# A change to a kernel

A Trainium2 kernel in raw Bass. Each change is traced through the code before it is run; then its result is given, and at the end why.

## The inputs

From the reference program:

~~~python
D_MODEL = 1024
BATCH = 1
SEQ = 512
DEPTH = 2
DEC_BATCH = 8
DEC_SEQ = 1
PAST_LEN = 4096
PAGE_SIZE = 128
N_META = 16
N_MIXERS = 2
N_RET_LAYERS = (DEPTH + 1) // 2
N_CONV_LAYERS = DEPTH // 2
RET_HEADS = 4
RET_DK = D_MODEL // RET_HEADS
RET_DV = 2 * RET_DK
RET_VDIM = RET_HEADS * RET_DV
RET_IN = 2 * D_MODEL + 2 * RET_VDIM
RET_CHUNK = 128
ROPE_BASE = 10000.0
CONV_DIM = D_MODEL
CONV_WIDTH = 3
D_FF = 2816
FFN_CONV_WIDTH = 3
NORM_EPS = 1e-6
GN_EPS = 1e-6
kernel_name = "retnet_shortconv_convffn_decoder_step"
_drawn_inputs = setup_inputs
def setup_inputs(seed: int = 0) -> dict:
    key = jax.random.key(seed)
    ks = jax.random.split(key, 20)
    nrm = jax.random.normal
    f32 = jnp.float32
    return {
        "x_prompt": nrm(ks[0], (BATCH, SEQ, D_MODEL), f32),
        "x_sample": nrm(ks[1], (DEC_BATCH, DEC_SEQ, D_MODEL), f32),
        "state_ret": 0.05 * nrm(ks[2], (N_RET_LAYERS, DEC_BATCH, RET_HEADS, RET_DK, RET_DV), f32),
        "state_conv": nrm(ks[3], (N_CONV_LAYERS, DEC_BATCH, CONV_WIDTH - 1, CONV_DIM), f32),
        "state_ffn": nrm(ks[4], (DEPTH, DEC_BATCH, FFN_CONV_WIDTH - 1, D_FF), f32),
        "meta_tokens": nrm(ks[5], (N_META, D_MODEL), f32),
        "norm_mix": 1.0 + 0.05 * nrm(ks[6], (DEPTH, D_MODEL), f32),
        "norm_ffn": 1.0 + 0.05 * nrm(ks[7], (DEPTH, D_MODEL), f32),
        "norm_final": 1.0 + 0.05 * nrm(ks[8], (D_MODEL,), f32),
        "w_ret_in": nrm(ks[9], (N_RET_LAYERS, D_MODEL, RET_IN), f32) * D_MODEL ** -0.5,
        "w_ret_out": nrm(ks[10], (N_RET_LAYERS, RET_VDIM, D_MODEL), f32) * RET_VDIM ** -0.5,
        "w_sc_in": nrm(ks[11], (N_CONV_LAYERS, D_MODEL, 3 * CONV_DIM), f32) * D_MODEL ** -0.5,
        "w_sc_conv": nrm(ks[12], (N_CONV_LAYERS, CONV_WIDTH, CONV_DIM), f32) * CONV_WIDTH ** -0.5,
        "w_sc_out": nrm(ks[13], (N_CONV_LAYERS, CONV_DIM, D_MODEL), f32) * CONV_DIM ** -0.5,
        "w_ffn_in": nrm(ks[14], (DEPTH, D_MODEL, 2 * D_FF), f32) * D_MODEL ** -0.5,
        "w_ffn_conv": nrm(ks[15], (DEPTH, FFN_CONV_WIDTH, D_FF), f32) * FFN_CONV_WIDTH ** -0.5,
        "b_ffn_conv": 0.02 * nrm(ks[16], (DEPTH, D_FF), f32),
        "w_ffn_out": nrm(ks[17], (DEPTH, D_FF, D_MODEL), f32) * D_FF ** -0.5,
    }
def setup_inputs(seed=0):
    import zlib
    import numpy as np
    out = dict(_drawn_inputs(seed))
    spreads = {}
    factors = {'b_ffn_conv': 3.849}
    for name, (base, spread) in spreads.items():
        noise = np.random.default_rng([zlib.crc32(name.encode()), seed]).standard_normal(out[name].shape)
        drawn = base * np.exp(spread * noise) if base else spread * noise
        out[name] = __import__('jax').numpy.asarray(drawn.astype(out[name].dtype))
    for name, factor in factors.items():
        out[name] = (out[name] * factor).astype(out[name].dtype)
    return out
~~~

## The kernel

This version passes the check below. Parts that the changes do not touch are left out, as marked.

~~~python
from contextlib import ExitStack
import numpy as np
import concourse.bass as bass
from concourse import mybir
F32 = mybir.dt.float32
F32R = mybir.dt.float32r
ACT = mybir.ActivationFunctionType
ALU = mybir.AluOpType
P = 128
D = 1024
KD = D // P
N_META, SEQ, NB = 16, 512, 8
TP = N_META + SEQ
T = TP + NB
HEADS, DK, DV = 4, 256, 512
VDIM = HEADS * DV
DFF = 2816
JF = DFF // P
# ... lines 19 to 31 left out
N_SC = T - 12
UNIT = 1024
NR, NS = 2, 4
U_HEAD = 16
U_FFN_IN = [HEADS * U_HEAD, HEADS * U_HEAD + 44 + 22 + 24 + 8]
U_FFN_OUT = [u + 44 for u in U_FFN_IN]
U_SC_IN = U_FFN_OUT[0] + 22
# ... lines 39 to 45 stand in the diff
DOWN = PAIR_A + PAIR_B
XW_RET = X_SETUP + 8 * HEADS
XW_FFN = [XW_RET + 8, XW_RET + 24]
XW_SC = XW_RET + 16
N_CONST = 9
# ... lines 51 to 62 left out
def build(nc, io):
    ctx = ExitStack()
    def sem(name):
        return ctx.enter_context(nc.semaphore(name))
    def sb(name, shape, dt=F32, scope=ctx):
        return scope.enter_context(nc.sbuf_tensor(name, shape, dt))
    with ctx:
        X = sb("x_res", [P, KD, T])
        with ExitStack() as s0:
            YT = sb("y_t", [P, KD, 520], scope=s0)
# ... lines 73 to 77 left out
        with ExitStack() as s8:
            KMH = sb("mid_state_hi", [P, 2 * DV], F32R, scope=s8)
            KML = sb("mid_state_lo", [P, 2 * DV], F32R, scope=s8)
# ... lines 81 to 83 left out
        CF = sb("ffn_consts", [P, JF, FF_ROWS])
# ... lines 85 to 96 left out
        VSCR = nc.dram_tensor("v_scratch", (NB, DV), F32, kind="Internal").ap()
        with ExitStack() as s1:
            SQ = sb("x_squares", [P, KD, T], scope=s1)
        with ExitStack() as s2:
            with ExitStack() as s3:
                VH = sb("v_rows_hi", [P, 4, DV], F32R, scope=s3)
                VL = sb("v_rows_lo", [P, 4, DV], F32R, scope=s3)
            ZRH = sb("ret_z_hi", [P, 4, N_RET], F32R, scope=s2)
            ZRL = sb("ret_z_lo", [P, 4, N_RET], F32R, scope=s2)
            S = sb("states", [P, NB, 2 * DV], scope=s2)
            O = sb("q_k_or_out", [P, 4, T], scope=s2)
            Q, K = O[:, 0:2, :], O[:, 2:4, :]
            with ExitStack() as s6:
                V = sb("v_rows", [P, 5, DV], scope=s6)
                PR = sb("scores", [P, PCOL[4]], scope=s6)
                VS = sb("v_tail_stack", [P, DV], F32R, scope=s6)
            VB = sb("v_bcast", [P, NB, DV], scope=s2)
            KT = sb("k_tail_stack", [P, DK], F32R, scope=s2)
            with ExitStack() as s7:
                KNH = sb("k_rows_hi", [P, 4, DK], F32R, scope=s7)
                KNL = sb("k_rows_lo", [P, 4, DK], F32R, scope=s7)
            G = sb("gate", [P, 4 * N_RET], scope=s2)
            KV = G[:, 0:2 * DV]
            SE = sb("scores_end", [P, 24], scope=s2)
            SS = sb("scores_end_stack", [P, 24], F32R, scope=s2)
            SH = sb("sample_rows_hi", [P, DV], F32R, scope=s2)
            QG = sb("dec_q", [P, 2, NB], scope=s2)
            ONE_OF = sb("sample_ones", [P, 2, TILE], scope=s2)
            KD8 = sb("dec_k", [P, 2, NB], scope=s2)
            DEC = sb("decay", [P, DEC_ALL], scope=s2)
            QLH = sb("late_q_hi", [P, 2, N_LATE + NB], F32R, scope=s2)
            QLL = sb("late_q_lo", [P, 2, N_LATE + NB], F32R, scope=s2)
            COS = sb("cos_r", [P, T], scope=s2)
# ... lines 130 to 138 stand in the diff
        const_in, ffn_in, tab_in = sem("const_in"), sem("ffn_in"), sem("tab_in")
        x_in = [sem(f"x_in{k}") for k in range(KD)]
        raw_in = [sem(f"raw_in{r}") for r in range(NR)]
        dec_in = sem("dec_in")
        s_in = [sem(f"s_in{b}") for b in range(NB)]
        s_out = [sem(f"s_out{b}") for b in range(NB)]
        v_sent, kv_sent, copied, sent = (
            sem("v_sent"), sem("kv_sent"), sem("copied"), sem("sent"))
        vb_in = [sem(f"vb_in{half}") for half in range(2)]
# ... lines 148 to 155 left out
        h_tail, tail_read, v_tail = sem("h_tail"), sem("v_tail_raw_read"), sem("v_tail")
# ... lines 157 to 159 left out
        vs_base, ss_set, ss_hi, ss_lo = sem("stack_sample_rows"), sem("scores_end_ones"), sem("scores_end_hi"), sem("scores_end_lo")
# ... lines 161 to 163 left out
        inner_done = sem("inner_done")
# ... lines 165 to 168 left out
        v_ready, kn_ready, kv_ready = sem("v_ready"), sem("kn_ready"), sem("kv_ready")
# ... lines 170 to 176 left out
        h_lo, ss_sum, r_ready, rn_ready = sem("h_lo_ready"), sem("ss_sum"), sem("r_ready"), sem("rn_ready")
        rope, qm_ready, p_ready, s_upd = sem("rope"), sem("qm_ready"), sem("p_ready"), sem("s_upd")
        o_sum, o_cent, o_sum2 = sem("o_sum"), sem("o_cent"), sem("o_sum2")
        g_rs, g_lin, z_mul, z_lo = sem("g_rs"), sem("g_lin"), sem("z_mul"), sem("ret_z_lo_ready")
# ... lines 181 to 183 left out
        ys_out, ys_sent = sem("ys_out"), sem("ys_sent")
# ... lines 185 to 204 left out
        w_all = io["w_units"]
        block = ctx.enter_context(nc.Block())
        @block.gpsimd
        def _(pool):
# ... lines 209 to 223 left out
            pool.memset(SEEDT[:, 4:5], 0.0).then_inc(sc_read, SEED)
            pool.memset(ONE_OF[:], 0.0).then_inc(const_ready, 1)
            pool.memset(KT[:].bitcast(F32), 0.0).then_inc(const_ready, 1)
            pool.memset(QLH[:, :, N_LATE:].bitcast(F32), 0.0).then_inc(const_ready, 1)
            pool.memset(QLL[:, :, N_LATE:].bitcast(F32), 0.0).then_inc(const_ready, 1)
# ... lines 229 to 262 stand in the diff
                need = m * i + (c + 1)
                sp.wait_ge(hi_ready, need)
                sp.wait_ge(lo_ready, need)
                if c == U_SC_IN + 4:
                    sp.sem_inc(head_stored, 1)
                src = w_all[bass.ds(m * i + c, 1)].rearrange("o p n -> (o p) n")
                sp.dma_start(RAW[:, c % NR, :], src).then_inc(raw_in[c % NR], 16)
            def in_heads(h, n):
                if 6 <= n <= 9:
                    sp.wait_ge(tail_read, 4 * h + (n - 5))
# ... lines 273 to 278 stand in the diff
            sp.dma_start(RAW[:, 0, 512:], w_all[0, :, 512:]).then_inc(raw_in[0], 16)
            x_tile(2)
            x_tile(3)
            in_heads(0, 1)
            for k in range(4, KD):
                x_tile(k)
            in_heads(0, 2)
            sp.dma_start(COS[:], io["cos"]).then_inc(tab_in, 16)
            sp.dma_start(SIN[:], io["sin"]).then_inc(tab_in, 16)
            in_heads(0, 3)
            sp.dma_start(CD[:], io["model_consts"]).then_inc(const_in, 16)
            sp.dma_start(CF[:], io["ffn_consts"]).then_inc(ffn_in, 16)
            def ffn_in_unit(l, i, n):
                load(U_FFN_IN[l] + 4 * i + n)
            def next_unit(h, n):
                if h < HEADS - 1:
# ... lines 295 to 324 stand in the diff
                    load(U_FFN_OUT[l] + n)
                    if n == 4:
                        sp.wait_ge(gf_kept, JF * (l + 1))
                        sp.dma_start(io["ffn_last"][l], GF[l][:].rearrange("p t j -> p (t j)")).then_inc(sent, 16)
            ffn_units(0)
            with sp.Fori(0, 4) as i:
# ... lines 331 to 334 left out
            sp.wait_ge(gc_kept, KD)
            sp.dma_start(io["conv_last"], GC[:].rearrange("p t j -> p (t j)")).then_inc(sent, 16)
            ffn_units(1)
            for b in range(4):
                sp.wait_ge(rows_dve, FIN_ROWS[b])
                sp.wait_ge(rows_act, FIN_ROWS[b])
                sp.dma_start(io["y_prompt"][0, P * b:P * (b + 1), :], YN[:, b, :]).then_inc(sent, 16)
            sp.wait_ge(copied, 48)
            sp.wait_ge(sent, 16 * (4 + 2 + 1))
            sp.wait_ge(ys_sent, 16)
        @block.tensor
        def _(pe):
            mm = pe.matmul
            def three(s, w, lhs, xh, xl, first, last):
                wh, wl = lhs
                for n, (a, b) in enumerate(((wh, xh), (wh, xl), (wl, xh))):
                    lo = 0
                    for half, at, n_col in spans(w):
                        out = mm(PS[:, 2 * s + half, at:at + n_col], a, b[:, lo:lo + n_col],
                                 start=first and n == 0, stop=last and n == 2)
# ... lines 355 to 380 left out
            def norm_statistic(norm, x_all, n):
                pe.wait_ge(ss_sum, 7 * (norm + 1))
                pe.wait_ge(x_written, x_all)
                statistic(3, MEAN_D, TMP[:, 2, 0:n], n // 2).then_inc(stat_done, 1)
            def first_qk():
# ... lines 386 to 398 left out
                for k in range(1, KD):
                    if k == 1:
                        pe.wait_ge(part_lo, 2)
                    elif k % 4 in (0, 2):
# ... lines 403 to 410 left out
                pe.wait_ge(ss_sum, 7)
# ... lines 412 to 420 left out
            def head(h, first, last):
# ... lines 422 to 435 left out
                def samples(b0):
# ... lines 437 to 443 left out
                for n in range(4, 8):
                    if n > 5:
                        samples(4 * (n - 6))
# ... lines 447 to 506 left out
                def early_values(dt):
                    for j in range(2):
                        m0, mn = BLK[j]
                        q0 = max(m0, C_RET)
                        mm(PS[:, 2 * INNER[dt], CUT + q0:2 * CUT], V[0:mn, j, dt * P:(dt + 1) * P],
# ... lines 512 to 514 left out
                    pe.wait_ge(mid_lo, 2 * h + e + 1)
                    km = slice(e * DV + dt * P, e * DV + (dt + 1) * P)
                    for q, (k, c) in enumerate(((KMH, QLH), (KMH, QLL), (KML, QLH))):
                        mm(PS[:, 2 * INNER[dt] + 1, 0:N_LATE + NB], k[:, km], c[:, e, :], start=e == 0 and q == 0, stop=False)
                def late_values(dt):
                    at = 2 * INNER[dt] + 1
# ... lines 521 to 535 stand in the diff
                        pe.wait_ge(kv_sum, h + 1)
                    if dt == 3:
                        pe.wait_ge(o_ready, 4 * h + 1)
                    early_values(dt)
                    for e in range(2):
                        mid_queries(dt, e)
                    late_values(dt).then_inc(inner_done, 1)
# ... lines 543 to 577 left out
                for p, kks in ((0, (0, 1)), (1, (0, 1)), (0, (2, 3)), (1, (2, 3)), (2, (0, 1, 2, 3)), (3, (0, 1, 2, 3))):
# ... lines 579 to 585 left out
                    for kk in kks:
                        if p == 0:
                            pe.wait_ge(z_lo, 4 * h + (kk + 1))
# ... lines 589 to 592 left out
            for h in range(HEADS):
                head(h, h == 0, h == HEADS - 1)
            def ffn(l, norm):
# ... lines 596 to 599 left out
                def body(i, first):
                    if first:
                        pe.wait_ge(x_written, x_all - 2)
                        pair_of_k(c0, PAIR_A, u0, w, h_ready=8 * norm, between=lambda: norm_statistic(norm, x_all, n_in))
                        pe.wait_ge(rstd, norm + 1)
                    else:
                        pe.wait_ge(up_read, 2 * i + (JF * l + SEED))
                        pair_of_k(c0, PAIR_A, u0, w, 4, i)
                        pe.wait_ge(gate_read, 2 * i + JF * l)
                    pair_of_k(c0 + 4, PAIR_B, u0 + 2, wo, 4, i)
                body(0, True)
                with pe.Fori(1, JF // 2) as i:
                    body(i, False)
                parts = ((0, 256, 256), (1, 0, 264)) if l == 1 else spans(wo)
                def down(t, c, j, kk, only=None):
                    at = kk * 512 + t * P
                    wh, wl = WH[:, c % NS, at:at + P], WL[:, c % NS, at:at + P]
                    for q, (a, z) in enumerate(((wh, ZH), (wh, ZL), (wl, ZH))):
                        lo = 0
                        for half, to, n_col in parts:
                            if only in (None, half):
                                out = mm(PS[:, 2 * DOWN[t] + half, to:to + n_col], a, z[:, j, lo:lo + n_col],
                                         start=j == 0 and q == 0, stop=j == JF - 1 and q == 2)
                            lo += n_col
                    return out
                for n in range(22 if l == 0 else 20):
# ... lines 626 to 631 left out
                    for kk, t in order:
                        j = 2 * v + kk
                        if g == 0 and t == 0:
                            pe.wait_ge(ff_lo, JF * l + 8 * l + j + 1)
                        if j == 0:
                            if g == 1:
                                pe.wait_ge(x_written, XW_FFN[l] - 8 + t + 1)
                            elif t == 0:
                                pe.wait_ge(up_read, JF * (l + 1) + SEED)
                            elif t >= 2:
                                pe.wait_ge(gate_read, JF * (l + 1) + t - 3)
# ... lines 643 to 648 left out
            def final(down):
# ... lines 650 to 658 left out
                def row_squares(tile, half, first=False, last=False):
                    for b in (2 * half, 2 * half + 1):
                        out = mm(PS[:, FIN_STAT[half], 300 + b:301 + b], TMP[:, tile, b * P:b * P + P], MEAN_D[:, 0:1],
                                 start=first and b == 2 * half, stop=last and b == 2 * half + 1)
                    return out
                def sample_squares(tile, first=False, last=False):
                    return mm(PS[:, FIN_STAT[2], 308:316], MEAN_D[:], TMP[:, tile, SEQ:SEQ + NB], start=first, stop=last)
# ... lines 666 to 671 left out
                for t in finish(1):
                    if t == 0:
# ... lines 674 to 677 left out
                        row_squares(FIN_SQ[3], 0, last=True).then_inc(fin_stat, 1)
# ... lines 679 to 693 left out
                row_squares(FIN_SQ[3], 1, last=True).then_inc(fin_stat, 1)
# ... lines 695 to 704 left out
                sample_squares(FIN_SQ[3], last=True).then_inc(fin_stat, 1)
            ffn(0, 1)
            w = N_SC // 2
            def sc_body(i, first):
                for pair in range(2):
                    for which in range(3):
                        slots = PAIRS[(pair + which) % 2]
                        n = pair * 6 + which * 2
                        if first and n == 0:
                            pe.wait_ge(x_written, XW_FFN[0] - 2)
                            pair_of_k(12, slots, U_SC_IN, w, h_ready=16,
                                      between=lambda: norm_statistic(2, XW_FFN[0], N_SC))
# ... lines 717 to 722 left out
            with pe.Fori(1, 2) as i:
                sc_body(i, False)
            for n in range(8):
# ... lines 726 to 734 left out
                for kk in range(4):
                    k = 4 * half + kk
                    if pair == 0:
                        pe.wait_ge(ff_lo, JF + k + 1)
                    for e in range(2):
                        out = three(slots[e], w, lhs_pair(c, kk, e), ZH[:, k, :], ZL[:, k, :], k == 0, k == KD - 1)
# ... lines 741 to 743 left out
        def _(act):
            fn = act.activation
            act.dma_start(MIX[:], io["mix_gain"].rearrange("p k o -> p (k o)")).then_inc(mix_in, 16)
# ... lines 747 to 751 left out
            def norm_tile(k, norm, c, n, g):
# ... lines 753 to 756 left out
                if k >= 2:
                    act.wait_ge(ss_sum, 7 * norm + k - 1)
# ... lines 759 to 804 left out
            def outer(h, b):
                if b == 0:
                    act.wait_ge(z_mul, 8 * h + 8)
                if b in (0, NB // 2):
                    act.wait_ge(vb_in[b // (NB // 2)], 16 * h + 16)
                if b >= 2:
                    act.wait_ge(s_upd, 8 * h + (b - 1))
                for e in range(2):
                    at = (b % 2) * 1024 + e * DV
                    fn(G[:, at:at + DV], VB[:, b, :], ACT.Copy, scale=KD8[:, e, b:b + 1]).then_inc(samp_kv, 1)
            def head(h, first, last):
                def fold(b0):
# ... lines 817 to 819 left out
                    for c in range(4):
                        act.wait_ge(s_in[b0 + c], 16 * h + 16)
                        fn(FOLD[:, c, :], S[:, b0 + c, 0:DV], ACT.Copy, scale=QG[:, 0, b0 + c:b0 + c + 1]).then_inc(fold_some, 1)
# ... lines 823 to 838 left out
                for b in range(4):
# ... lines 840 to 843 left out
                    fn(V[:, b, :], PS[:, 2 + b, :], ACT.Copy, scale=RN[:, b:b + 1]).then_inc(v_ready, 1)
# ... lines 845 to 856 left out
                act.wait_ge(v_tail, 4 * h + 4)
                act.wait_ge(vs_base, h + 1)
                for at in (0, 32):
                    fn(VS[at:at + 24, :], V[0:24, 4, :], ACT.Copy).then_inc(vs_hi, 1)
                act.wait_ge(p_ready, 5 * h + 5)
                act.wait_ge(ss_set, 1)
                for at in (0, 64):
                    fn(SS[at:at + 24, :], SE[0:24, :], ACT.Copy).then_inc(ss_hi, 1)
# ... lines 865 to 875 left out
                for dt in range(4):
                    act.wait_ge(inner_done, 4 * h + (dt + 1))
# ... lines 878 to 880 left out
                act.wait_ge(kv_sent, 16 * h + 16)
# ... lines 882 to 899 left out
                silu(3)
                z_round(2)
                z_round(3)
                split_hi(10 + NS, U_HEAD, h)
                split_hi(11 + NS, U_HEAD, h)
# ... lines 905 to 912 stand in the diff
                            norm_tile(k, 1, C_RET, N_RET, D_FFN)
                if last:
                    split_hi(15 + NS, U_HEAD, h)
            for h in range(HEADS):
                head(h, h == 0, h == HEADS - 1)
# ... lines 918 to 931 stand in the diff
                        j = 2 * i + t
                        fn(TMP[:, 2 + t, 0:n_out - NB], TMP[:, t, 2:n_out - 6], ACT.Identity,
                           bias=CF[:, bass.ds(j, 1), FF_BIAS + l], scale=CF[:, bass.ds(j, 1), FF_CONV + 3 * l]).then_inc(conv_some, 1)
                        fn(TMP[:, 2 + t, n_out - NB:n_out], CF[:, bass.ds(j, 1), 16 * l:16 * l + NB].rearrange("p o b -> p (o b)"),
                           ACT.Copy).then_inc(conv_some, 1)
                    split_hi(u0 + 2 + NS, 4, i)
                    for t in range(2):
# ... lines 939 to 953 stand in the diff
                    if m % 11 == 10 and (g is not None or m == 10):
                        for k in range(4 * (m // 11), 4 * (m // 11) + 4):
                            act.wait_ge(x_written, XW_FFN[l] - 8 + k + 1)
                            norm_tile(k, norm_no, c, n, g)
                    c_u = U_FFN_OUT[l] + m + NS
# ... lines 959 to 961 left out
            down_norm(0, 2, 12, N_SC, D_MIX + 1)
            def sc_body(i, first):
                for pair in range(2):
                    for n in range(4):
                        split_hi(U_SC_IN + NS + 6 * pair + n, 12, i)
                        if first and pair == 0 and n == 0:
                            act.wait_ge(stat_done, 3)
                            root(3, N_SC // 2, halves(R[:, 12:]), rstd)
                    for t in range(2):
                        j = 4 * i + 2 * pair + t
                        act.wait_ge(sc_read, 12 * i + (SEED + 6 * pair + 3 + t))
                        fn(TMP[:, 2 + t, 2:N_SC - NB], TMP[:, t, 0:N_SC - NB - 2], ACT.Copy,
                           scale=CD[:, bass.ds(j, 1), D_CONV]).then_inc(conv_some, 1)
                        fn(TMP[:, 2 + t, N_SC - NB:N_SC], CD[:, bass.ds(j, 1), D_STATE:D_STATE + NB].rearrange("p o b -> p (o b)"),
# ... lines 976 to 978 left out
                    for t in range(2):
                        act.wait_ge(sc_read, 12 * i + (SEED + 6 * pair + 5 + t))
                        fn(ZH[:, bass.ds(4 * i + 2 * pair + t, 1), :].rearrange("p o n -> p (o n)"), TMP[:, 2 + t, 0:N_SC],
                           ACT.Copy).then_inc(ff_hi, 1)
            sc_body(0, True)
            with act.Fori(1, 2) as i:
# ... lines 985 to 994 left out
            def fin_square(half, t):
                c0, c1 = (FIN_A, FIN_B)[half]
                act.wait_ge(fin_x, 4 * half + t + 1)
                if half == 0 and t < 2:
                    act.wait_ge(ss_sum, 31)
# ... lines 1000 to 1021 left out
            act.wait_ge(fin_stat, 2)
            fn(RN[:, 2:4], PS[:, FIN_STAT[1], 302:304], ACT.Sqrt, bias=EPST[:]).then_inc(fin_root, 1)
            act.wait_ge(fin_rn, 2)
            act.wait_ge(fin_t, 6)
            fin_rows(2, 1, 3)
            act.wait_ge(fin_t, 8)
# ... lines 1028 to 1033 stand in the diff
            def split_lo(c, m=0, i=0):
                dve.wait_ge(hi_ready, m * i + (NR + c + 1))
                tt(WL[:, c % NS, :], RAW[:, c % NR, :], WH[:, c % NS, :].bitcast(F32), ALU.subtract).then_inc(lo_ready, 1)
            def norm_tile(k, norm, c, n, g):
                if g is not None:
# ... lines 1039 to 1042 left out
                if k == 1:
                    tt(TMP[:, 2, 0:n], TMP[:, 0, 0:n], TMP[:, 1, 0:n], ALU.add).then_inc(ss_sum, 1)
                elif k > 1:
                    dve.wait_ge(ss_sum, 7 * norm + k - 1)
                    tt(TMP[:, 2, 0:n], TMP[:, 2, 0:n], TMP[:, k % 2, 0:n], ALU.add).then_inc(ss_sum, 1)
# ... lines 1048 to 1057 left out
            def sum_x(k):
                dve.wait_ge(h_sq, k + 1)
                if k > 1:
                    dve.wait_ge(ss_sum, k - 1)
                tt(TMP[:, 2, :], SQ[:, 0, :] if k == 1 else TMP[:, 2, :], SQ[:, k, :], ALU.add).then_inc(ss_sum, 1)
# ... lines 1063 to 1092 left out
            def prepare(dst, s0, s1, w0, w1, bias, n):
# ... lines 1094 to 1096 left out
                c = G[:, JF * NB:(JF + n) * NB].rearrange("p (j b) -> p j b", b=NB)
# ... lines 1098 to 1106 left out
            def prepare_all():
                dve.wait_ge(ffn_in, 16)
                for l in range(2):
                    st = CF[:, :, 16 * l:16 * l + 16].rearrange("p j (b r) -> p j r b", r=2)
                    w0 = FF_CONV + 3 * l
                    prepare(CF[:, :, 16 * l:16 * l + NB], st[:, :, 0, :], st[:, :, 1, :], CF[:, :, w0:w0 + 1],
                            CF[:, :, w0 + 1:w0 + 2], CF[:, :, FF_BIAS + l:FF_BIAS + l + 1], JF)
# ... lines 1114 to 1127 left out
            def update(h, b):
                dve.wait_ge(samp_kv, 16 * h + (2 * b + 2))
                at = (b % 2) * 1024
                stt(S[:, b, :], S[:, b, :], DEC[:, DEC_STATE:DEC_STATE + 1], G[:, at:at + 1024], ALU.mult, ALU.add).then_inc(s_upd, 1)
            def head(h, first, last):
# ... lines 1133 to 1164 left out
                def fold(b0):
                    for c in range(4):
                        b = b0 + c
                        dve.wait_ge(fold_some, NB * h + b + 1)
                        stt(FOLD[:, c, :], S[:, b, DV:], QG[:, 1, b:b + 1], FOLD[:, c, :], ALU.mult, ALU.add).then_inc(fold_ready, 1)
# ... lines 1170 to 1185 left out
                for c in range(4):
                    dve.tensor_copy(V[0:24, 4, c * P:(c + 1) * P], VT[TILE * c:TILE * c + 24, :]).then_inc(v_tail, 1)
                dve.wait_ge(rn_ready, 2)
                for b in range(4):
                    dve.wait_ge(v_ready, 5 * h + b + 2)
                    dve.wait_ge(v_hi, 4 * h + b + 1)
                    tt(VL[:, b, :], V[:, b, :], VH[:, b, :].bitcast(F32), ALU.subtract).then_inc(v_lo, 1)
                    if b < 2:
                        dve.wait_ge(v_tail, 4 * h + 4)
# ... lines 1195 to 1204 left out
                tt(PR[:, C_RET:PCOL[1]], PS[:, 2, C_RET:CUT], DEC[:, C_RET:CUT], ALU.mult).then_inc(p_ready, 1)
# ... lines 1206 to 1208 left out
                tt(PR[:, PCOL[1]:PCOL[2]], PS[:, 4, 0:P], DEC[:, 0:P], ALU.mult).then_inc(p_ready, 1)
                tt(PR[:, PCOL[2]:PCOL[3]], PS[:, 5, 0:N_LATE], DEC[:, 0:N_LATE], ALU.mult).then_inc(p_ready, 1)
                dve.wait_ge(score_done, 3 * h + 3)
                tt(PR[:, PCOL[3]:PCOL[4]], PS[:, 0, 0:144], DEC[:, 0:144], ALU.mult).then_inc(p_ready, 1)
                tt(SE[0:24, :], PS[0:24, 0, 144:168], DEC[0:24, DEC_TAIL:DEC_TAIL + 24], ALU.mult).then_inc(p_ready, 1)
# ... lines 1214 to 1217 left out
                tt(VS[64:88, :], V[0:24, 4, :], VS[0:24, :].bitcast(F32), ALU.subtract).then_inc(vs_lo, 1)
# ... lines 1219 to 1223 left out
                dve.wait_ge(ss_hi, 2 * h + 2)
                tt(SS[32:56, :], SE[0:24, :], SS[0:24, :].bitcast(F32), ALU.subtract).then_inc(ss_lo, 1)
# ... lines 1226 to 1238 left out
                tt(KV, PS[:, 6:8, :].rearrange("p e v -> p (e v)"), KMH[:].bitcast(F32), ALU.add).then_inc(kv_sum, 1)
                dve.wait_ge(kv_sum, h + 1)
                tt(KV, KV, KML[:].bitcast(F32), ALU.add).then_inc(kv_ready, 1)
# ... lines 1242 to 1263 left out
                def z_rest(dt):
                    dve.wait_ge(z_hi, 4 * h + (dt + 1))
                    tt(ZRL[:, dt, :], O[:, dt, C_RET:], ZRH[:, dt, :].bitcast(F32), ALU.subtract).then_inc(z_lo, 1)
                dve.wait_ge(unit_done, U_HEAD * h + (NS + 10))
                dve.wait_ge(kv_sent, 16 * h + 16)
# ... lines 1269 to 1292 left out
                for p in range(4):
                    dve.wait_ge(unit_done, U_HEAD * h + (NS + 13 + p))
                    for e in range(2):
                        x = halves(X[:, 2 * p + e, C_RET:])
                        tt(x, x, slot(PAIRS[p % 2][e], N_RET // 2), ALU.add).then_inc(x_written, 1)
                    if not (last and p == 3):
                        split_lo(NS + 12 + p, U_HEAD, h)
# ... lines 1300 to 1307 stand in the diff
                head(h, h == 0, h == HEADS - 1)
# ... lines 1309 to 1327 stand in the diff
                    split_lo(u0 + 1 + NS, 4, i)
                    for t in range(2):
                        j = 2 * i + t
                        dve.wait_ge(up_read, 2 * i + (JF * l + SEED + t + 1))
                        ts(GF[l][:, :, bass.ds(j, 1)].rearrange("p n o -> p (n o)"), TMP[:, t, n_in - 10:n_in], 1.0, None, ALU.mult).then_inc(gf_kept, 1)
                        dve.wait_ge(conv_some, 4 * i + ((2 * JF + 16) * l + 2 * t + 2))
                        stt(TMP[:, 2 + t, 0:n_out - NB], TMP[:, t, 3:n_out - 5], CF[:, bass.ds(j, 1), FF_CONV + 3 * l + 1],
                            TMP[:, 2 + t, 0:n_out - NB], ALU.mult, ALU.add).then_inc(conv_sum, 1)
                    for t in range(2):
                        j = 2 * i + t
                        dve.wait_ge(conv_sum, 4 * i + (2 * JF * l + 2))
                        stt(TMP[:, 2 + t, 0:n_out], TMP[:, t, 4:n_in], CF[:, bass.ds(j, 1), FF_CONV + 3 * l + 2],
                            TMP[:, 2 + t, 0:n_out], ALU.mult, ALU.add).then_inc(conv_sum, 1)
                    split_lo(u0 + 2 + NS, 4, i)
                    dve.wait_ge(conv_sum, 4 * i + (2 * JF * l + 4))
                    dve.wait_ge(unit_done, 4 * i + (u0 + NS + 4))
                    for t in range(2):
                        tt(halves(TMP[:, t, 4:n_in]), slot(PAIR_B[t], n_out // 2), halves(R[:, c0 + 4:]), ALU.mult).then_inc(gate_read, 1)
                    split_lo(u0 + 3 + NS, 4, i)
                    for t in range(2):
                        dve.wait_ge(gate_read, 2 * i + (JF * l + t + 1))
                        dve.wait_ge(ff_silu, 2 * i + (JF * l + t + 1))
                        tt(TMP[:, 2 + t, 0:n_out], TMP[:, 2 + t, 0:n_out], TMP[:, t, 4:n_in], ALU.mult).then_inc(ff_mul, 1)
                    for t in range(2):
                        dve.wait_ge(ff_hi, 2 * i + ((JF + 8) * l + t + 1))
# ... lines 1353 to 1360 stand in the diff
                for m in range(22):
                    c_u = U_FFN_OUT[l] + m + NS
                    if m % 11 == 10 and (g is not None or m == 10):
                        grp = m // 11
                        for t in range(5):
                            if t < 3:
                                dve.wait_ge(down_done, 6 * l + 3 * grp + t + 1)
                            elif t == 3:
# ... lines 1369 to 1382 left out
            down_norm(0, 2, 12, N_SC, D_MIX + 1)
            R2 = TMP[:, 4, 0:N_SC]
            def sc_body(i, first):
                w = N_SC // 2
                for pair in range(2):
# ... lines 1388 to 1396 left out
                    else:
                        dve.wait_ge(ff_hi, 4 * i + (JF + 2 * pair))
                    dve.wait_ge(unit_done, 12 * i + (U_SC_IN + NS + n0 + 2))
                    for t in range(2):
                        tt(halves(TMP[:, t, 0:N_SC]), slot(PAIRS[pair][t], w), halves(R2), ALU.mult).then_inc(sc_read, 1)
# ... lines 1402 to 1405 left out
                    for t in range(2):
                        u = halves(TMP[:, t, 0:N_SC])
                        tt(u, u, slot(PAIRS[1 - pair][t], w), ALU.mult).then_inc(sc_read, 1)
                    for t in range(2):
                        j = 4 * i + 2 * pair + t
                        dve.wait_ge(sc_read, 12 * i + (SEED + n0 + 3 + t))
                        ts(GC[:, :, bass.ds(j, 1)].rearrange("p n o -> p (n o)"), TMP[:, t, N_SC - 10:N_SC], 1.0, None, ALU.mult).then_inc(gc_kept, 1)
                        dve.wait_ge(conv_some, 8 * i + (2 * JF + 4 * pair + 2 * t + 2))
                        a = TMP[:, 2 + t, 2:N_SC - NB]
                        stt(a, TMP[:, t, 1:N_SC - NB - 1], CD[:, bass.ds(j, 1), D_CONV + 1], a, ALU.mult, ALU.add).then_inc(sc_step, 1)
                    dve.wait_ge(sc_step, 12 * i + (2 + n0 + 2))
                    for t in range(2):
                        j = 4 * i + 2 * pair + t
                        a = TMP[:, 2 + t, 2:N_SC]
                        stt(a, TMP[:, t, 2:N_SC], CD[:, bass.ds(j, 1), D_CONV + 2], a, ALU.mult, ALU.add).then_inc(sc_step, 1)
                    dve.wait_ge(sc_step, 12 * i + (2 + n0 + 4))
                    for t in range(2):
                        a = TMP[:, 2 + t, 0:N_SC]
# ... lines 1424 to 1427 left out
                    for t in range(2):
                        a = halves(TMP[:, 2 + t, 0:N_SC])
                        tt(a, a, slot(PAIRS[pair][t], w), ALU.mult).then_inc(sc_read, 1)
                    split_lo(U_SC_IN + NS + n0 + 5, 12, i)
                    for t in range(2):
                        dve.wait_ge(ff_hi, 4 * i + (JF + 2 * pair + t + 1))
                        z = bass.ds(4 * i + 2 * pair + t, 1)
                        tt(ZL[:, z, :].rearrange("p o n -> p (o n)"), TMP[:, 2 + t, 0:N_SC],
                           ZH[:, z, :].rearrange("p o n -> p (o n)").bitcast(F32), ALU.subtract).then_inc(ff_lo, 1)
            sc_body(0, True)
            with dve.Fori(1, 2) as i:
                sc_body(i, False)
            for n in range(8):
                if n % 2 == 1:
                    dve.wait_ge(unit_done, U_SC_OUT + n + NS + 1)
                    for t in range(2):
                        x = halves(X[:, n - 1 + t, 12:])
                        tt(x, x, slot(PAIRS[(n // 2) % 2][t], N_SC // 2), ALU.add).then_inc(x_written, 1)
# ... lines 1446 to 1458 left out
            def fin_sums(half, t):
                c0, c1 = (FIN_A, FIN_B)[half]
                dve.wait_ge(fin_sq, 4 * half + t + 1)
                if t == 0:
                    dve.wait_ge(ss_sum, 31)
# ... lines 1464 to 1498 left out
            tt(YS[:], YT[:, :, SEQ:], R[:, 0:NB].rearrange("p (o b) -> p o b", o=1).broadcast_to(wide), ALU.mult).then_inc(ys_out, 1)
def shape_constants():
# ... lines 1501 to 1505 left out
    lg = np.log(1.0 - 2.0 ** (-5.0 - np.arange(HEADS)))
    p, n = np.arange(P), np.arange(TP)
    decay = np.zeros((HEADS, P, DEC_ALL), np.float32)
    diff = n[None, 0:N_LATE] - p[:, None]
    for h in range(HEADS):
# ... lines 1511 to 1523 left out
def weight_units(w_ret_in, w_ret_out, w_sc_in, w_sc_out, w_ffn_in, w_ffn_out):
# ... lines 1525 to 1529 left out
    for h in range(HEADS):
# ... lines 1531 to 1539 left out
    for l in range(2):
        for i in range(JF // 2):
# ... lines 1542 to 1557 left out
_INS = ["state_ret", "state_conv", "state_ffn"]
_OUTS = [("y_prompt", (1, SEQ, D)), ("y_sample", (P, KD * NB)), ("ret_p", (1, 1, HEADS, DK, DV)),
         ("ret_s", (1, NB, HEADS, DK, DV)), ("ffn_last", (2, P, 10 * JF)), ("conv_last", (P, 10 * KD)),
         ("ffn_s0", (2, NB, DFF)), ("conv_s0", (NB, D))]
def kernel(**inputs):
# ... lines 1563 to 1565 left out
    arrays, io = {}, {}
# ... lines 1567 to 1575 left out
    given.update(shape_constants())
    for name, a in given.items():
        a = np.ascontiguousarray(a)
        arrays[f"in_{name}_dram"] = a
        io[name] = nc.dram_tensor(f"in_{name}_dram", a.shape, mybir.dt.from_np(a.dtype), kind="ExternalInput").ap()
    for name, shape in _OUTS:
        io[name] = nc.dram_tensor(f"out_{name}_dram", shape, F32, kind="ExternalOutput").ap()
    build(nc, io)
    r = _run(nc, [arrays], core_ids=[0])
    out = {name: np.asarray(r.results[0][f"out_{name}_dram"]) for name, _ in _OUTS}
    ffn = out["ffn_last"].reshape(2, P, 10, JF).transpose(0, 2, 3, 1).reshape(2, 10, DFF)
    conv = out["conv_last"].reshape(P, 10, KD).transpose(1, 2, 0).reshape(10, D)
    y_sample = out["y_sample"].reshape(P, KD, NB).transpose(2, 1, 0).reshape(NB, 1, D)
    return (out["y_prompt"], y_sample, out["ret_p"], out["ret_s"],
            conv[None, None, 0:2], np.stack([out["conv_s0"], conv[2:]], axis=1)[None],
            ffn[:, None, 0:2], np.stack([out["ffn_s0"], ffn[:, 2:]], axis=2))
~~~

## The check

Each version is built for the chip and then run in the instruction-level simulator with its race detector on. The run must end, and the outputs must be finite and agree with the reference within bounds. A version can fail by a data race, a semaphore race, a deadlock, NaN or inf, wrong values, a read of memory that it has not written, or a refusal by the build. The simulator fills memory that was never written with NaN and refuses most reads of bytes that still belong to an earlier tile.

## Change 1, to the kernel above

~~~diff
--- before.py
+++ after.py
@@ -39,7 +39,8 @@
 U_SC_OUT = U_SC_IN + 24
 U_ALL = U_FFN_OUT[1] + 22
 X_SETUP = 0
-UPDATES = (((), (0, 1), (2, 3), (4, 5, 6, 7)), ((0, 1), (2, 3), (), ()))
+UPDATES = ((), (0, 1), (2, 3), (4, 5, 6, 7))
+FFN_UPDATES = ((0, 1, 2, 3), (4, 5, 6, 7))
 PAIR_A, PAIR_B = (1, 2), (0, 3)
 PAIRS = (PAIR_A, PAIR_B)
 INNER = (1, 2, 3, 1)
@@ -130,9 +131,10 @@
             SIN = sb("sin_r", [P, T], scope=s2)
         with ExitStack() as s4:
             ZH = sb("z_hi", [P, JF, N_SC], F32R, scope=s4)
-            ZL = sb("z_lo", [P, JF, N_SC], F32R, scope=s4)
             GF = [sb(f"ffn_last{l}", [P, 10, JF], scope=s4) for l in range(2)]
             GC = sb("conv_last", [P, 10, KD], scope=s4)
+            sb("z_gap", [P, 360], scope=s4)
+            ZL = sb("z_lo", [P, JF, N_SC], F32R, scope=s4)
         with ExitStack() as s5:
             YN = sb("y_rows", [P, 4, D], scope=s5)
             YS = sb("y_samples", [P, KD, NB], scope=s5)
@@ -229,34 +231,6 @@
             pool.wait_ge(const_ready, N_CONST + 1)
             for g in range(2):
                 pool.memset(ONE_OF[:, g, 24 + 4 * g:26 + 4 * g], 1.0).then_inc(const_ready, 1)
-            st_in = io["state_ret"][0].rearrange("b h (i e) v -> b h i (e v)", e=2)
-            st_out = io["ret_s"][0].rearrange("b h (i e) v -> b h i (e v)", e=2)
-            kv_dst = io["ret_p"][0, 0].rearrange("h (i e) v -> h i (e v)", e=2)
-            def state_stream(h):
-                def broadcast():
-                    for half in range(2):
-                        b = half * NB // 2
-                        pool.dma_start(VB[:, b:b + NB // 2, :], VSCR[b:b + NB // 2, :].partition_broadcast(P)).then_inc(vb_in[half], 16)
-                for b in range(NB):
-                    if h > 0:
-                        pool.wait_ge(s_out[b], 16 * h)
-                    elif b == 0:
-                        pool.wait_ge(ss_sum, 7)
-                    pool.dma_start(S[:, b, :], st_in[b, h]).then_inc(s_in[b], 16)
-                pool.wait_ge(v_tail, 4 * h + 4)
-                pool.dma_start(VSCR, V[16:24, 4, :]).then_inc(v_sent, 16)
-                pool.wait_ge(kv_ready, h + 1)
-                pool.dma_start(kv_dst[h], KV).then_inc(kv_sent, 16)
-                pool.wait_ge(v_sent, 16 * h + 16)
-                pool.wait_ge(inner_done, 4 * h + 4)
-                broadcast()
-                for b in range(NB):
-                    pool.wait_ge(s_upd, NB * h + (b + 1))
-                    pool.dma_start(st_out[b, h], S[:, b, :]).then_inc(s_out[b], 16)
-            for h in range(HEADS):
-                state_stream(h)
-            pool.wait_ge(ys_out, 1)
-            pool.dma_start(io["y_sample"], YS[:].rearrange("p k b -> p (k b)")).then_inc(ys_sent, 16)
         @block.sync
         def _(sp):
             def load(c, m=0, i=0):
@@ -273,6 +247,9 @@
                 load(n, U_HEAD, h)
             def x_tile(k):
                 sp.dma_start(X[:, k, :], io["x_all"][:, k, :]).then_inc(x_in[k], 16)
+            st_in = io["state_ret"][0].rearrange("b h (i e) v -> b h i (e v)", e=2)
+            st_out = io["ret_s"][0].rearrange("b h (i e) v -> b h i (e v)", e=2)
+            kv_dst = io["ret_p"][0, 0].rearrange("h (i e) v -> h i (e v)", e=2)
             for n in range(2):
                 sp.dma_start(RAW[:, 0, 256 * n:256 * n + 256], w_all[0, :, 256 * n:256 * n + 256]).then_inc(part_in[n], 16)
                 x_tile(n)
@@ -295,30 +272,67 @@
                     in_heads(h + 1, n)
                 else:
                     ffn_in_unit(0, 0, n)
+            def store_state(h, b):
+                sp.wait_ge(s_upd, NB * h + (b + 1))
+                sp.dma_start(st_out[b, h], S[:, b, :]).then_inc(s_out[b], 16)
             def head(h, first, last):
-                for n in range(4, 6):
-                    in_heads(h, n)
+                def load_state(b):
+                    if not first:
+                        sp.wait_ge(s_out[b], 16 * h)
+                    sp.dma_start(S[:, b, :], st_in[b, h]).then_inc(s_in[b], 16)
+                if first:
+                    for n in range(4, 6):
+                        in_heads(h, n)
                 if first:
                     sp.wait_ge(ss_sum, 7)
                 else:
                     sp.wait_ge(s_upd, NB * h)
                 sp.dma_start(DEC[:], io["decay"][h]).then_inc(dec_in, 16)
-                for n in range(6, 16):
+                for b in range(NB):
+                    load_state(b)
+                for n in range(6, 11):
                     in_heads(h, n)
+                sp.wait_ge(v_tail, 4 * h + 4)
+                sp.dma_start(VSCR, V[16:24, 4, :]).then_inc(v_sent, 16)
+                for n in range(11, 14):
+                    in_heads(h, n)
+                sp.wait_ge(kv_ready, h + 1)
+                sp.dma_start(kv_dst[h], KV).then_inc(kv_sent, 16)
+                in_heads(h, 14)
+                sp.wait_ge(v_sent, 16 * h + 16)
+                sp.wait_ge(inner_done, 4 * h + 4)
+                for half in range(2):
+                    b = half * NB // 2
+                    sp.dma_start(VB[:, b:b + NB // 2, :], VSCR[b:b + NB // 2, :].partition_broadcast(P)).then_inc(vb_in[half], 16)
+                in_heads(h, 15)
                 for n in range(4):
                     next_unit(h, n)
+                if last:
+                    for n in range(2):
+                        ffn_in_unit(0, 1, n)
+                else:
+                    for p in (1, 2):
+                        for b in UPDATES[p]:
+                            store_state(h, b)
+                        next_unit(h, 3 + p)
+                    for b in UPDATES[3]:
+                        store_state(h, b)
             for h in range(HEADS):
                 head(h, h == 0, h == HEADS - 1)
             for l in range(2):
                 sp.dma_start(io["ffn_s0"][l], io["state_ffn"][l, :, 1, :]).then_inc(copied, 16)
             sp.dma_start(io["conv_s0"], io["state_conv"][0, :, 1, :]).then_inc(copied, 16)
             def ffn_units(l):
-                if l == 1:
-                    for n in range(4):
-                        ffn_in_unit(l, 0, n)
-                for n in range(4):
-                    ffn_in_unit(l, 1, n)
-                with sp.Fori(2, JF // 2) as i:
+                if l == 0:
+                    for i in range(2):
+                        ffn_in_unit(l, i + 1, 2)
+                        for b in FFN_UPDATES[i]:
+                            store_state(HEADS - 1, b)
+                        ffn_in_unit(l, i + 1, 3)
+                        if i == 0:
+                            for n in range(2):
+                                ffn_in_unit(l, 2, n)
+                with sp.Fori(3 if l == 0 else 0, JF // 2) as i:
                     for n in range(4):
                         load(U_FFN_IN[l] + n, 4, i)
                 for n in range(22):
@@ -521,15 +535,16 @@
                     for j in range(2, 4):
                         mm(PS[:, at, BLK[j][0] - CUT:TP - CUT], V[:, j, dt * P:(dt + 1) * P], PR[:, PCOL[j]:PCOL[j + 1]], start=False, stop=False)
                     return mm(PS[:, at, 4 * P - CUT:T - CUT], VS[:, dt * P:(dt + 1) * P], SS[:], start=False, stop=True)
-                pe.wait_ge(p_ready, 5 * h + 5)
-                pe.wait_ge(ss_hi, 2 * h + 2)
+                pe.wait_ge(p_ready, 5 * h + 2)
                 pe.wait_ge(const_ready, QL_ZERO)
-                pe.wait_ge(ss_lo, h + 1)
                 early_values(0)
                 key_value_end(0)
                 mid_queries(0, 0)
                 key_value_end(1).then_inc(kv_done, 1)
                 mid_queries(0, 1)
+                pe.wait_ge(p_ready, 5 * h + 5)
+                pe.wait_ge(ss_hi, 2 * h + 2)
+                pe.wait_ge(ss_lo, h + 1)
                 late_values(0).then_inc(inner_done, 1)
                 for dt in range(1, 4):
                     if dt == 2:
@@ -905,8 +920,9 @@
                 for p in range(4):
                     if not (last and p == 3):
                         split_hi(12 + p + NS, U_HEAD, h)
-                    for b in UPDATES[last][p]:
-                        outer(h, b)
+                    if not last:
+                        for b in UPDATES[p]:
+                            outer(h, b)
                     if last:
                         for k in (2 * p, 2 * p + 1):
                             act.wait_ge(x_written, XW_RET - 8 + k + 1)
@@ -918,14 +934,13 @@
             def ffn(l, norm_no):
                 c0, n_in = (8, 528) if l == 0 else (12, 524)
                 n_out, u0 = n_in - 4, U_FFN_IN[l]
-                def body(i, first):
+                def body(i, first, samples=()):
                     split_hi(u0 + NS, 4, i)
                     if first:
                         act.wait_ge(stat_done, norm_no + 1)
                         root(3, n_in // 2, halves(R[:, c0:]), rstd)
-                    if first and l == 0:
-                        for b in range(4, NB):
-                            outer(HEADS - 1, b)
+                    for b in samples:
+                        outer(HEADS - 1, b)
                     split_hi(u0 + 1 + NS, 4, i)
                     for t in range(2):
                         act.wait_ge(up_read, 2 * i + (JF * l + SEED + t + 1))
@@ -939,15 +954,16 @@
                         act.wait_ge(conv_sum, 4 * i + (2 * JF * l + 3 + t))
                         fn(TMP[:, 2 + t, 0:n_out], TMP[:, 2 + t, 0:n_out], ACT.Silu).then_inc(ff_silu, 1)
                     split_hi(u0 + 3 + NS, 4, i)
-                    if first and l == 0:
-                        for b in range(NB):
-                            act.wait_ge(s_out[b], 16 * HEADS)
                     for t in range(2):
                         act.wait_ge(ff_mul, 2 * i + (JF * l + t + 1))
                         fn(ZH[:, bass.ds(2 * i + t, 1), 0:n_out].rearrange("p o n -> p (o n)"), TMP[:, 2 + t, 0:n_out],
                            ACT.Copy).then_inc(ff_hi, 1)
-                body(0, True)
-                with act.Fori(1, JF // 2) as i:
+                body(0, True, FFN_UPDATES[0] if l == 0 else ())
+                if l == 0:
+                    body(1, False, FFN_UPDATES[1])
+                    for b in range(NB):
+                        act.wait_ge(s_out[b], 16 * HEADS)
+                with act.Fori(2 if l == 0 else 1, JF // 2) as i:
                     body(i, False)
             def down_norm(l, norm_no, c, n, g):
                 for m in range(22):
@@ -1028,6 +1044,8 @@
             fin_rows(3, 1, 5)
             act.wait_ge(fin_stat, 3)
             fn(R[:, 0:NB], PS[:, FIN_STAT[2], 308:316], ACT.Sqrt, bias=EPST[:]).then_inc(fin_root, 1)
+            act.wait_ge(ys_out, 1)
+            act.dma_start(io["y_sample"], YS[:].rearrange("p k b -> p (k b)")).then_inc(ys_sent, 16)
         @block.vector
         def _(dve):
             tt, ts, stt = dve.tensor_tensor, dve.tensor_scalar, dve.scalar_tensor_tensor
@@ -1300,8 +1318,9 @@
                     if last:
                         for k in (2 * p, 2 * p + 1):
                             norm_tile(k, 1, C_RET, N_RET, D_FFN)
-                    for b in UPDATES[last][p]:
-                        update(h, b)
+                    if not last:
+                        for b in UPDATES[p]:
+                            update(h, b)
                 if last:
                     split_lo(NS + 15, U_HEAD, h)
             for h in range(HEADS):
@@ -1309,19 +1328,18 @@
             def ffn(l, norm_no):
                 c0, n_in = (8, 528) if l == 0 else (12, 524)
                 n_out, w, u0 = n_in - 4, n_in // 2, U_FFN_IN[l]
-                def body(i, first):
+                def body(i, first, samples=()):
                     split_lo(u0 + NS, 4, i)
                     if first:
                         dve.wait_ge(rstd, norm_no + 1)
                         dve.reciprocal(R[:, c0:], R[:, c0:]).then_inc(r_ready, 1)
                         dve.wait_ge(r_ready, norm_no + 1)
-                        if l == 0:
-                            for b in range(4, NB):
-                                update(HEADS - 1, b)
                         if l == 1:
                             dve.wait_ge(ff_hi, JF + 8)
                     else:
                         dve.wait_ge(ff_hi, 2 * i + (JF + 8) * l)
+                    for b in samples:
+                        update(HEADS - 1, b)
                     dve.wait_ge(unit_done, 4 * i + (u0 + NS + 2))
                     for t in range(2):
                         tt(halves(TMP[:, t, 0:n_in]), slot(PAIR_A[t], w), halves(R[:, c0:]), ALU.mult).then_inc(up_read, 1)
@@ -1353,8 +1371,10 @@
                         z = bass.ds(2 * i + t, 1)
                         tt(ZL[:, z, 0:n_out].rearrange("p o n -> p (o n)"), TMP[:, 2 + t, 0:n_out],
                            ZH[:, z, 0:n_out].rearrange("p o n -> p (o n)").bitcast(F32), ALU.subtract).then_inc(ff_lo, 1)
-                body(0, True)
-                with dve.Fori(1, JF // 2) as i:
+                body(0, True, FFN_UPDATES[0] if l == 0 else ())
+                if l == 0:
+                    body(1, False, FFN_UPDATES[1])
+                with dve.Fori(2 if l == 0 else 1, JF // 2) as i:
                     body(i, False)
             def down_norm(l, norm_no, c, n, g):
                 n_out = 524 - 4 * l
~~~

### Trace

1. Hunks in order.
- `UPDATES` loses its last-head row. `FFN_UPDATES` puts samples 0-3 and 4-7 of the last head into FFN bodies 0 and 1.
- Scope s4 becomes ZH, GF[0], GF[1], GC, `z_gap` (360 floats), ZL. Before it was ZH, ZL, GF, GC.
- The Pool state stream is removed. Its S loads, VSCR, KV, VB and S stores go to the `sp` queue, and y_sample goes to `act`.
- `sp` head and `ffn_units(0)` reorder the loads around the stores.
- PE: the `p_ready` wait drops to 5h+2 before `early_values(0)`. The full waits move down to `late_values(0)`.
- ACT: `outer` for the last head runs in FFN bodies 0 and 1. The `s_out` waits now follow body 1.
- DVE: `update` for the last head runs in bodies 0 and 1. Loops start at 2 for l=0.

2. Waits removed with the Pool block. For the S load the old wait was `s_out[b]` at 16h, or `ss_sum` 7 for the first head. The new code has `sp.wait_ge(ss_sum, 7)` before DEC and the loads, and `if not first: sp.wait_ge(s_out[b], 16 * h)`. `v_tail`, `kv_ready`, `v_sent`, `inner_done`, `s_upd` and `ys_out` all reappear with the same values. No DMA lost its guard. The moved copies have no cast or accumulate, so the SP and ACT queues may issue them.

3. Does the `sp` order deadlock in the last head? `load(c)` needs `hi_ready` and `lo_ready` at c+1, and the splits carry a seed of NR=4, so unit c-4 must have been split. U_FFN_IN[0]=64. The queue issues 64-67, 68, 69, then 70, stores 0-3, 71, 72, 73, 74, stores 4-7, 75, then Fori from i=3 (unit 76).
Body 0 splits units 68, 69, 70, 71 (`u0 + n + NS`). Its samples sit after unit 68's split, and 68 is queued before stores 0-3. Load 70 needs unit 66, a last-head split. Body 1 starts with unit 72, queued before stores 4-7. Load 74 needs unit 70, split in body 0. The DVE wait `ff_hi` at 2 in body 1 is met by ACT body 0. No cycle appears in the printed lines.

4. Middle heads: `next_unit(h, 3 + p)` with p=1,2 loads units 4 and 5 of the next head, and `if first` keeps those from loading twice. Stores 0,1 / 2,3 / 4-7 follow `UPDATES` 1, 2, 3, whose `update` calls depend on output units 12-15, already queued. This agrees.

5. PE's earlier start: `early_values(0)` reads V blocks 0, 1 and PR up to PCOL[2]. The `p_ready` increments come in the order PR0, PR1, PR2, PR3, SE, so 5h+2 covers both blocks. PR2, PR3 and SS are read only in `late_values`, after 5h+5, `ss_hi` and `ss_lo`. The body of `key_value_end` is left out and is not judged.

6. Layout of scope s2, in bytes per partition from its base A. N_RET pairs with `R[:, c0:]` where c0=8 and n_in=528, so 528 is taken. s3 closes before ZRH is allocated. ZRH is 4*528*4 = 8448, ZRL the same, so S begins at 16896 and takes 8*1024*4 = 32768, ending at 49664. O takes 8576, to 58240. VB takes 16384, to 74624. KT ends at 75648, G at 84096.

7. Layout of s4, opened after s2 closes and so from the same A. ZH is 22*524*4 = 46112. Each GF is 10*22*4 = 880, which is 896 if tensors start on 32-byte steps. GC is 320, the gap 1440. With that rounding ZL starts at 46112+1792+320+1440 = 49664, exactly where S ends. Unrounded it would be 49632. The exact match supports the rounding and the shared base.

8. Do the ZH and ZL rows of bodies 0 and 1 touch live data? ZH rows 0-3 cover 0..8384, inside ZRH, which is dead by then. ZH first reaches S at row 8 (16768..18864), body 4, after ACT's `act.wait_ge(s_out[b], 16 * HEADS)`. ZL rows 0-3 cover 49664..58048, inside O, whose last-head values are already consumed. ZL row 4 reaches VB in body 2. Every VB read increments `samp_kv`, which DVE awaits in `update` for b=7 during body 1. The Z tensors are safe.

9. What of GF[0], which now sits at 46112..46992? S[:, 7, :] covers 16896+7*4096 = 45568 to 49664. GF[0] is therefore inside the row of sample 7, at element 136 onward. GF[1] and GC lie there too, but are written much later. Any N_RET near 528 shifts S by too little to avoid this: the overlap is hundreds of bytes.

10. When does DVE write it? `ts(GF[l][:, :, bass.ds(j, 1)]...)` runs in body 0 for j=0,1, after only `dve.wait_ge(up_read, ...)`, which DVE itself produced. Sample 7's state for head 3 was loaded before the folds and is updated in body 1 (`FFN_UPDATES[1]` = 4..7). Thus in body 0, 20 floats of each partition of S[7] are replaced by FFN tail values. In body 1 `update(3, 7)` then reads those floats, multiplies and adds. No printed wait on `gf_kept` by DVE stands between that write and that read.

11. Body 1 again: `update(3, 7)` raises `s_upd` to 32, and `store_state(3, 7)` on `sp` starts the DMA reading S[:, 7, :]. DVE goes on and writes GF[0] columns j=2,3 (n*88+8 and +12 bytes), after waiting only for `unit_done`, `hi_ready`, `conv_some` and its own `up_read`. The completion `s_out[7]` is awaited by ACT only after its body 1. DVE body 1's GF write needs nothing from that wait. Nothing orders the DMA read against the body 1 writes. The Trainium skill says engines run independently and unsynchronised access to the same memory is a hazard; no semaphore here supplies an order.

12. Was it closed earlier by position? In the old order GF followed ZL, at 92224, past S; the new order moved it into S[7] while the store of S[7] moved later. Both parts of the diff make the conflict.

13. Weighing: the unordered pair in step 11 exists on every schedule, so the race detector should report it during the run. The overwritten state of step 10 would also give wrong ret_s values, but that comparison comes only at the end. Forecast: a data race between the DVE writes of GF[0] and the DMA store of S[:, 7, :].

Verdict before the run: it fails with a data race (chance of passing: 4 in 100).

### Result

The version read memory that it had not written, or went out of bounds.

~~~text
RuntimeError: Attempt to read data for sbuf tensor states (id: 32) accessed memory that's potentially conflicting with
  - ffn_last0 (line 69, 
~~~

## Trying a fix

Step 10 found it: the refused read of `states` (id 32) conflicts with `ffn_last0`, GF[0]; the message is cut after `line 69, `. GF[0] needs bytes outside S until its last store. GF[1] and GC, first written after those stores, may stay; moving them all would cost more space.

~~~diff
--- before.py
+++ after.py
@@ -132,8 +132,9 @@
         with ExitStack() as s4:
             ZH = sb("z_hi", [P, JF, N_SC], F32R, scope=s4)
-            GF = [sb(f"ffn_last{l}", [P, 10, JF], scope=s4) for l in range(2)]
+            GF1 = sb("ffn_last1", [P, 10, JF], scope=s4)
             GC = sb("conv_last", [P, 10, KD], scope=s4)
-            sb("z_gap", [P, 360], scope=s4)
+            sb("z_gap", [P, 584], scope=s4)
             ZL = sb("z_lo", [P, JF, N_SC], F32R, scope=s4)
+            GF = [sb("ffn_last0", [P, 10, JF], scope=s4), GF1]
         with ExitStack() as s5:
             YN = sb("y_rows", [P, 4, D], scope=s5)
~~~

The gap grows by 896 bytes, so ZL still starts at 49664 and GF[0] takes 95776 to 96672, past S and past what `outer` and `update` read. GF[1] and GC are written only after ACT's `s_out` waits. Risks: the scope grows by 896 bytes, though s2 probably reaches that far already; the bytes probably held tables or late queries, dead by body 0; and a fault in the moved DMA order may have been hidden. Chance of passing: 82 in 100.

The patched version passed the check.

The run confirms that with `ffn_last0` past S the version passes; it was not run on a chip. The patch cures the overlap, adds no wait and gives up no part of the change, only 896 more bytes in `s4`. "past what `outer` and `update` read" rests on a left-out width: `update` reads DEC, whose `DEC_ALL` is not printed. That the moved bytes were dead is likewise a guess, though the run bears it out.

## Why change 1 failed

The message decides the case: a read of `states` was refused because its bytes conflict with `ffn_last0`, which had been placed and written there. Before the change `GF[0]` lay past S, and ZL, which began inside sample 7's row, was guarded by ACT's `s_out` waits in body 0.

A chip would be harmed: by the code, FFN values replace 20 floats per partition of sample 7's state, which is then stored to `ret_s` (not run).

The trace in hindsight. Steps 9 and 10 reached the cause; step 13 ranked it wrongly. It said the overwritten state "would also give wrong ret_s values, but that comparison comes only at the end", and so put step 11's race first. The check's own text says that the simulator refuses most reads of bytes that still belong to an earlier tile. Here `ffn_last0` had been written on those bytes, so step 10 was a failure at the read itself, certain because write and read stand on one engine in program order, with DVE's `conv_sum` wait of body 0 between them.

The order was printed too. `store_state` has `sp.wait_ge(s_upd, NB * h + (b + 1))`, so the store of sample 7 cannot start before `update(3, 7)` has read the row. The refused read therefore comes before the race of step 11 can arise.

Step 11's unordered pair is a second consequence of the same overlap, not run. The patched version does not have it, since `GF[0]` lies past S there. The recounted addresses in steps 6 to 9 hold.

Step 3 misread the seed: `NR, NS = 2, 4` makes NR 2, so `load(c)` needs unit c-2 split, not c-4; load 70 needs unit 68 and load 74 needs unit 72. Each of these is split at the start of its body, before the samples, so the finding of no cycle still stands.

To carry over. When a change moves a buffer onto bytes of an older one that is still in use, find the first read of the old buffer after the new write, on each engine and in each DMA. Where that read is ordered after the new write, this simulator in most cases refuses it at once, so rank it ahead of any later race on the same bytes.
